# FFN paired gate/up projection: reordered weight stream, new bank assignment, and a vector-seeded PSUM accumulation for the last product bank

A Trainium2 kernel in Tile, reviewed for correctness before it was run.

## The reference

~~~python
import math
import jax, jax.numpy as jnp
from jax import lax
import numpy as np
D_MODEL = 2048
BATCH = 1
SEQ = 256
DEPTH = 2
N_A_LAYERS = DEPTH // 2
N_B_LAYERS = DEPTH - N_A_LAYERS
GLA_HEADS = 4
GLA_DK = D_MODEL // 2
GLA_DV = D_MODEL
GLA_HK = GLA_DK // GLA_HEADS
GLA_HV = GLA_DV // GLA_HEADS
GATE_RANK = 16
GATE_TAU = 16.0
GLA_CHUNK = 64
GLA_IN = 2 * GLA_DK + 2 * GLA_DV + GATE_RANK
DIFF_HEADS = 8
DIFF_HD = D_MODEL // DIFF_HEADS // 2
Q_BLOCK = 128
LAMBDA_INIT_STD = 0.1
REL_BUCKETS = 32
REL_MAX_EXACT = REL_BUCKETS // 2
REL_MAX_DIST = 128
D_FF = ((8 * D_MODEL // 3 + 255) // 256) * 256
EPS = 1e-6
kernel_name = "yoco_gla_diffattn_hybrid"
def rmsnorm(x, g):
    xf = x.astype(jnp.float32)
    y = xf * lax.rsqrt(jnp.mean(xf * xf, axis=-1, keepdims=True) + EPS)
    return (y * g.astype(jnp.float32)).astype(x.dtype)
def swiglu(h, w_gate_up, w_down):
    gate, up = jnp.split(h @ w_gate_up, 2, axis=-1)
    return (jax.nn.silu(gate) * up) @ w_down
def _to_chunks(t, n_heads, head_dim):
    b, s, _ = t.shape
    return t.reshape(b, s // GLA_CHUNK, GLA_CHUNK, n_heads, head_dim).transpose(0, 3, 1, 2, 4)
def gla_mixer(h, w_in, w_fgate, b_fgate, g_norm, w_out):
    b, s, _ = h.shape
    f32 = jnp.float32
    proj = h @ w_in
    q, k, v, r, g_lr = jnp.split(
        proj, [GLA_DK, 2 * GLA_DK, 2 * GLA_DK + GLA_DV, 2 * GLA_DK + 2 * GLA_DV], axis=-1)
    log_a = jax.nn.log_sigmoid((g_lr @ w_fgate + b_fgate).astype(f32)) / GATE_TAU
    q = _to_chunks(q.astype(f32), GLA_HEADS, GLA_HK) * (GLA_HK ** -0.5)
    k = _to_chunks(k.astype(f32), GLA_HEADS, GLA_HK)
    v = _to_chunks(v.astype(f32), GLA_HEADS, GLA_HV)
    bcum = jnp.cumsum(_to_chunks(log_a, GLA_HEADS, GLA_HK), axis=-2)
    b_last = bcum[..., -1:, :]
    q_dec = q * jnp.exp(bcum)
    k_inv = k * jnp.exp(-bcum)
    k_end = k * jnp.exp(b_last - bcum)
    causal = jnp.tril(jnp.ones((GLA_CHUNK, GLA_CHUNK), dtype=bool))
    att = jnp.where(causal, jnp.einsum('bhncd,bhnjd->bhncj', q_dec, k_inv), 0.0)
    o_intra = jnp.einsum('bhncj,bhnje->bhnce', att, v)
    def step(state, xs):
        qd, ke, vc, dec = xs
        o = jnp.einsum('bhcd,bhde->bhce', qd, state)
        state = dec[..., None] * state + jnp.einsum('bhcd,bhce->bhde', ke, vc)
        return state, o
    xs = (jnp.moveaxis(q_dec, 2, 0), jnp.moveaxis(k_end, 2, 0), jnp.moveaxis(v, 2, 0),
          jnp.moveaxis(jnp.exp(b_last[..., 0, :]), 2, 0))
    state0 = jnp.zeros((b, GLA_HEADS, GLA_HK, GLA_HV), f32)
    _, o_inter = lax.scan(step, state0, xs)
    o = o_intra + jnp.moveaxis(o_inter, 0, 2)
    o = o.transpose(0, 2, 3, 1, 4).reshape(b, s, GLA_HEADS, GLA_HV)
    gate = jax.nn.silu(r.astype(f32)).reshape(b, s, GLA_HEADS, GLA_HV)
    o = rmsnorm(o, g_norm) * gate
    return o.reshape(b, s, GLA_DV).astype(h.dtype) @ w_out
def t5_bucket(dist):
    n = jnp.maximum(dist, 0)
    nf = jnp.maximum(n, 1).astype(jnp.float32)
    large = REL_MAX_EXACT + (jnp.log(nf / REL_MAX_EXACT) / math.log(REL_MAX_DIST / REL_MAX_EXACT)
                             * (REL_BUCKETS - REL_MAX_EXACT)).astype(jnp.int32)
    large = jnp.minimum(large, REL_BUCKETS - 1)
    return jnp.where(n < REL_MAX_EXACT, n, large)
def shared_kv(x, kv_norm_g, w_kv):
    b, s, _ = x.shape
    k, v = jnp.split(rmsnorm(x, kv_norm_g) @ w_kv, 2, axis=-1)
    k = k.astype(jnp.float32).reshape(b, s, DIFF_HEADS, 2, DIFF_HD).transpose(0, 2, 3, 1, 4)
    v = v.astype(jnp.float32).reshape(b, s, DIFF_HEADS, 2 * DIFF_HD).transpose(0, 2, 1, 3)
    return k, v
def diff_mixer(h, k_sh, v_sh, rel_bias_table, w_q, lam_q1, lam_k1, lam_q2, lam_k2,
               subln_g, w_out, lambda_init):
    b, s, _ = h.shape
    f32 = jnp.float32
    q = (h @ w_q).astype(f32).reshape(b, s, DIFF_HEADS, 2, DIFF_HD) * (DIFF_HD ** -0.5)
    n_blk = s // Q_BLOCK
    q_blocks = q.reshape(b, n_blk, Q_BLOCK, DIFF_HEADS, 2, DIFF_HD).transpose(1, 0, 3, 4, 2, 5)
    lam = (jnp.exp(jnp.sum(lam_q1.astype(f32) * lam_k1.astype(f32)))
           - jnp.exp(jnp.sum(lam_q2.astype(f32) * lam_k2.astype(f32))) + lambda_init)
    table = rel_bias_table.astype(f32)
    k_pos = jnp.arange(s)
    def attend(args):
        qb, start = args
        scores = jnp.einsum('bhmqd,bhmkd->bhmqk', qb, k_sh)
        dist = (start + jnp.arange(Q_BLOCK))[:, None] - k_pos[None, :]
        bias = jnp.take(table, t5_bucket(dist), axis=0)
        scores = scores + jnp.transpose(bias, (2, 0, 1))[None, :, None]
        scores = jnp.where(dist >= 0, scores, -jnp.inf)
        p = jax.nn.softmax(scores, axis=-1)
        a = p[:, :, 0] - lam * p[:, :, 1]
        return jnp.einsum('bhqk,bhke->bhqe', a, v_sh)
    o = lax.map(attend, (q_blocks, jnp.arange(n_blk) * Q_BLOCK))
    o = o.transpose(1, 0, 3, 2, 4).reshape(b, s, DIFF_HEADS, 2 * DIFF_HD)
    o = rmsnorm(o, subln_g) * (1.0 - lambda_init)
    return o.reshape(b, s, D_MODEL).astype(h.dtype) @ w_out
def setup_inputs(seed: int = 0) -> dict:
    key = jax.random.key(seed)
    ks = jax.random.split(key, 24)
    f32 = jnp.float32
    def nrm(k, shape, scale):
        return jax.random.normal(k, shape, f32) * scale
    def gain(k, shape):
        return 1.0 + 0.05 * jax.random.normal(k, shape, f32)
    return {
        "x": nrm(ks[0], (BATCH, SEQ, D_MODEL), 1.0),
        "rel_bias_table": nrm(ks[1], (REL_BUCKETS, DIFF_HEADS), 0.5),
        "kv_norm_g": gain(ks[2], (D_MODEL,)),
        "w_kv": nrm(ks[3], (D_MODEL, 2 * D_MODEL), D_MODEL ** -0.5),
        "gla_w_in": nrm(ks[4], (N_A_LAYERS, D_MODEL, GLA_IN), D_MODEL ** -0.5),
        "gla_w_fgate": nrm(ks[5], (N_A_LAYERS, GATE_RANK, GLA_DK), GATE_RANK ** -0.5),
        "gla_b_fgate": nrm(ks[6], (N_A_LAYERS, GLA_DK), 0.1),
        "gla_norm_g": gain(ks[7], (N_A_LAYERS, GLA_HV)),
        "gla_w_out": nrm(ks[8], (N_A_LAYERS, GLA_DV, D_MODEL), GLA_DV ** -0.5),
        "diff_w_q": nrm(ks[9], (N_B_LAYERS, D_MODEL, D_MODEL), D_MODEL ** -0.5),
        "diff_lam_q1": nrm(ks[10], (N_B_LAYERS, DIFF_HD), LAMBDA_INIT_STD),
        "diff_lam_k1": nrm(ks[11], (N_B_LAYERS, DIFF_HD), LAMBDA_INIT_STD),
        "diff_lam_q2": nrm(ks[12], (N_B_LAYERS, DIFF_HD), LAMBDA_INIT_STD),
        "diff_lam_k2": nrm(ks[13], (N_B_LAYERS, DIFF_HD), LAMBDA_INIT_STD),
        "diff_subln_g": gain(ks[14], (N_B_LAYERS, 2 * DIFF_HD)),
        "diff_w_out": nrm(ks[15], (N_B_LAYERS, D_MODEL, D_MODEL), D_MODEL ** -0.5),
        "pre_mix_g": gain(ks[16], (DEPTH, D_MODEL)),
        "post_mix_g": gain(ks[17], (DEPTH, D_MODEL)),
        "pre_ffn_g": gain(ks[18], (DEPTH, D_MODEL)),
        "post_ffn_g": gain(ks[19], (DEPTH, D_MODEL)),
        "ffn_w_gate_up": nrm(ks[20], (DEPTH, D_MODEL, 2 * D_FF), D_MODEL ** -0.5),
        "ffn_w_down": nrm(ks[21], (DEPTH, D_FF, D_MODEL), D_FF ** -0.5),
    }
def reference(x, rel_bias_table, kv_norm_g, w_kv, gla_w_in, gla_w_fgate, gla_b_fgate,
              gla_norm_g, gla_w_out, diff_w_q, diff_lam_q1, diff_lam_k1, diff_lam_q2,
              diff_lam_k2, diff_subln_g, diff_w_out, pre_mix_g, post_mix_g, pre_ffn_g,
              post_ffn_g, ffn_w_gate_up, ffn_w_down):
    k_sh = None
    v_sh = None
    for i in range(DEPTH):
        h = rmsnorm(x, pre_mix_g[i])
        if i < N_A_LAYERS:
            mix = gla_mixer(h, gla_w_in[i], gla_w_fgate[i], gla_b_fgate[i],
                            gla_norm_g[i], gla_w_out[i])
        else:
            if i == N_A_LAYERS:
                k_sh, v_sh = shared_kv(x, kv_norm_g, w_kv)
            j = i - N_A_LAYERS
            lambda_init = 0.8 - 0.6 * math.exp(-0.3 * i)
            mix = diff_mixer(h, k_sh, v_sh, rel_bias_table, diff_w_q[j], diff_lam_q1[j],
                             diff_lam_k1[j], diff_lam_q2[j], diff_lam_k2[j], diff_subln_g[j],
                             diff_w_out[j], lambda_init)
        x = x + rmsnorm(mix, post_mix_g[i])
        f = swiglu(rmsnorm(x, pre_ffn_g[i]), ffn_w_gate_up[i], ffn_w_down[i])
        x = x + rmsnorm(f, post_ffn_g[i])
    return x
_drawn_inputs = setup_inputs
def setup_inputs(seed=0):
    import zlib
    import numpy as np
    out = dict(_drawn_inputs(seed))
    spreads = {}
    factors = {}
    for name, (base, spread) in spreads.items():
        noise = np.random.default_rng([zlib.crc32(name.encode()), seed]).standard_normal(out[name].shape)
        drawn = base * np.exp(spread * noise) if base else spread * noise
        out[name] = __import__('jax').numpy.asarray(drawn.astype(out[name].dtype))
    for name, factor in factors.items():
        out[name] = (out[name] * factor).astype(out[name].dtype)
    return out
~~~

## The kernel before

This version passed the check below.

Parts that the change does not touch are left out, as marked.

~~~python
import math
from contextlib import ExitStack, contextmanager
import numpy as np
import concourse.bass as bass
import concourse.tile as tile
from concourse import mybir
from concourse._compat import with_exitstack
from concourse.masks import make_identity
F32 = mybir.dt.float32
F32R = mybir.dt.float32r
U8 = mybir.dt.uint8
AF = mybir.ActivationFunctionType
ALU = mybir.AluOpType
AX = mybir.AxisListType
P = 128
D = 2048
SEQ = 256
KT = D // P
C = 512
D_FF = 5632
GLA_HEADS = 4
GLA_DK = 1024
GATE_RANK = 16
RANKS = 3 * GATE_RANK
GATE_TAU = 16.0
CHUNK = 64
DIFF_HEADS = 8
DIFF_HD = 128
REL_BUCKETS = 32
REL_MAX_EXACT = 16
REL_MAX_DIST = 128
EPS = 1e-6
NEG = -1.0e30
LAMBDA_INIT = 0.8 - 0.6 * math.exp(-0.3 * 1)
FF_GROUPS = ((0, 1), (2, 3), (4, 5), (6, 7), (8,), (9, 10))
FAST_MIX = (0, 2, 4, 6)
FAST_FFN = (0, 2, 3, 4, 5, 6)
FAST_SECOND = (0, 2, 4, 6)
FAST_OUT = (0, 2, 3, 5)
FAST_V = (0, 2, 4, 5)
SKEW, LAST_SKEW = 7, 8
CHAIN = (3, 4, 5, 6)
FIRST_X = {1: [(1, 0), (0, 1)], 3: [(1, 1)], 5: [(0, 2)], 7: [(1, 2)], 9: [(0, 3)], 11: [(1, 3)]}
NRAW, NRING = 5, 9
EARLY_BEHIND, LATE_BEHIND, DOWN_BEHIND, GATE_BEHIND = 3, 3, 0, 0
NEW_SUMS = ('w_g',)
V_BEGIN, V_EVERY, V_Q = 16, 3, 1
def ffn_pairs(c):
    return FAST_SECOND if c == 1 else FAST_FFN
def ffn_steps():
    steps, waiting = [], []
    for grp in FF_GROUPS:
        for n, c in enumerate(grp):
            steps.append(("up", c))
            if waiting and (n or len(grp) > 1):
                steps.append(waiting.pop(0))
        if len(grp) == 1:
            steps.append(waiting.pop(0))
            waiting.append(("down", grp, (0, 1, 2, 3)))
        else:
            steps.append(("down", grp, (0, 1)))
            waiting.append(("down", grp, (2, 3)))
    return steps + waiting
def down_order(grp, chunks):
    if len(grp) == 2 and chunks == (0, 1):
        return [(c, half + s) for half in (0, 2) for c in chunks for s in range(2)]
    return [(c, s) for c in chunks for s in range(2 * len(grp))]
def weight_stream():
    out = []
    def chunk(name, n, ns=8, s0=0):
        out.extend((name, (n, s0 + s), "plain") for s in range(ns))
    def block(name, n):
        out.extend((name, (n, s), "plain") for s in range(2))
    def duo(c1, c2, fast):
        for s in range(8):
            if s in fast:
                out.extend(("duo", (c1, c2, s), kind) for kind in ("a", "b", "c", "d"))
            else:
                out.extend((name, (n, s), "plain") for name, n in (c1, c2))
    def ffn(i):
        for kind, which, *chunks in ffn_steps():
            if kind == "down":
                out.extend((f"w_d{i}", (c, 2 * which[0] + s), "plain") for c, s in down_order(which, *chunks))
            elif which == 0:
                chunk(f"w_gu{i}", 0)
                chunk(f"w_gu{i}", 11)
            else:
                duo((f"w_gu{i}", which), (f"w_gu{i}", 11 + which), ffn_pairs(which))
    chunk("gla_w_r", 0)
    out.append(("gla_w_lr", (0, 0), "beside"))
    for h in range(GLA_HEADS):
        for name in ("gla_w_k", "gla_w_q"):
            block(name, 2 * h)
            block(name, 2 * h + 1)
    chunk("gla_w_v", 0)
    for h in range(1, GLA_HEADS):
        duo(("gla_w_v", h), ("gla_w_r", h), FAST_MIX)
    def middle_duo(name, fast):
        chunk(name, 0)
        duo((name, 1), (name, 2), fast)
        chunk(name, 3)
    middle_duo("gla_w_out", FAST_OUT)
    ffn(0)
    chunk("w_v", 0)
    chunk("w_v", 3)
    duo(("w_v", 1), ("w_v", 2), FAST_V)
    for name in ("w_k", "diff_w_q"):
        for n in range(KT):
            block(name, n)
    middle_duo("diff_w_out", FAST_OUT)
    ffn(1)
    return out
def load_list(stream):
    out = []
    for name, idx, kind in stream:
        if kind in ("plain", "beside"):
            out.append((name, idx))
        elif kind == "a":
            out.extend((name, (n, idx[2])) for name, n in idx[:2])
    return out
class Split:
    def __init__(self, tiles):
        self.tiles = tiles
    def part(self, kt, n, sl, which):
        tile, k = self.tiles[kt // 8], kt % 8
        return tile[:, k : k + n, which, sl]
    def hi(self, kt, sl=slice(None)):
        return self.part(kt, 1, sl, 0)[:, 0, :]
    def lo(self, kt, sl=slice(None)):
        return self.part(kt, 1, sl, 1)[:, 0, :]
    def tokens(self, kt, b):
        sl = slice(b * P, (b + 1) * P)
        return self.hi(kt, sl), self.lo(kt, sl)
    def both(self, kt):
        return self.tiles[kt // 8][:, kt % 8, :, :].rearrange("p w t -> p (w t)")
class Forms:
    def __init__(self, pairs, always, tile):
        self.pairs, self.tiles, self.d = pairs, [tile], None
        self.plain = [k for k in range(KT) if k // 2 not in always]
    def all(self, i, p):
        return self.tiles[i // 4][:, i % 4, p, :, :]
    def fast(self, i, which):
        return tuple(self.all(i, p)[:, which, :] for p in range(2))
    def diff(self, kt):
        return tuple(self.d[:, self.plain.index(kt), p, :] for p in range(2))
class Trunk:
    def __init__(self, ctx, tc, t):
        self.ctx, self.tc, self.nc, self.t = ctx, tc, tc.nc, t
        def pool(name, **kw):
            return ctx.enter_context(tc.tile_pool(name=name, bufs=1, **kw))
# ... lines 151 to 169 left out
        self.ident = self.const.tile([P, P], F32, tag="ident", name="ident")
# ... lines 171 to 173 left out
    def acc(self):
        return self.psum.tile([P, C], F32, tag="acc", name=self.uid("acc"), bufs=6)
    def tp(self):
        return self.psum.tile([P, 4, P], F32, tag="tp", name=self.uid("tp"), bufs=2)
    def scratch(self):
        return self.hs.tile([P, C], F32, tag="hs", name=self.uid("hs"), bufs=3)
    def stat(self, w=4):
        return self.const.tile([P, w], F32, tag=f"stat{w}", name=self.uid("st"), bufs=8)
    def keep(self, name, w=1):
        return self.const.tile([P, w], F32, tag=name, name=name)
    def whole(self, i, shape, name, dt=F32):
        return self.big.tile(shape, dt, tag=f"big{i}", name=name)
# ... lines 186 to 192 left out
    def defer(self, ticks, fn):
        self.later.append([ticks, fn])
    def tick(self):
        for e in self.later:
            e[0] -= 1
# ... lines 198 to 201 left out
    def load(self):
        name, idx = self.loads[self.n_dma]
        raw = self.ring.tile([P, 1024], F32, tag="raw", name=self.uid("raw"), bufs=NRAW)
# ... lines 205 to 212 left out
    def places(self, w):
        if w == 1024:
            return [self.ring.tile([P, w], F32R, tag=n, name=self.uid(n), bufs=NRING) for n in ("hi", "lo")]
# ... lines 216 to 220 left out
        return [pool.tile([P, w], F32R, tag=n + "5", name=self.uid(n), bufs=bufs) for n in ("hi", "lo")]
    def split_halves(self, src):
# ... lines 223 to 228 left out
        return hi, lo
    def split(self, src, gp=False):
        nc = self.nc
        w = src.shape[-1]
# ... lines 233 to 249 left out
    def sums(self):
        nc = self.nc
        r1, r2 = self.pending
        t2 = self.narrow[0].tile([P, C], F32, tag="sum", name=self.uid("sum"))
# ... lines 254 to 262 left out
    def convert_ffn(self, kind):
# ... lines 264 to 266 left out
        if kind == "b":
            r1, r2 = self.pending
            t1 = self.narrow[0].tile([P, C], F32, tag="sum", name=self.uid("sum"))
# ... lines 270 to 278 left out
    def convert(self):
# ... lines 280 to 286 left out
        elif self.stream[n][1][0][0][:3] in NEW_SUMS:
            self.subs[n] = self.convert_ffn(kind)
        elif kind == "a":
            self.pending = self.raw(), self.raw()
            self.subs[n] = self.split(self.pending[0])
        else:
            if kind == "b":
                self.sums()
            self.subs[n] = self.split(self.pending["cbd".index(kind)])
        self.n_conv += 1
    def pump(self):
        n = len(self.stream)
        while self.n_conv < min(n, self.n_free + NRING, self.n_take + self.cap):
            self.convert()
            while self.n_dma < min(len(self.loads), self.n_done + NRAW):
                self.load()
    def take(self, name, idx, kind="plain"):
        n = self.n_take
        assert self.stream[n] == (name, idx, kind), (self.stream[n], name, idx, kind)
# ... lines 306 to 308 left out
    @contextmanager
    def behind(self, ahead):
        made = [n for n in self.parts if n < self.n_take + ahead]
        if not made or not ahead:
            yield
            return
        cast, rest = self.parts[max(made)]
        with self.tc.issue_after(cast), self.tc.issue_after(rest):
            yield
    def free(self):
        self.n_free += 1
        self.cap += self.n_free >= 8
        self.pump()
    def mm_act(self, ps, aT, b, s, wp, ns, onto=False):
        nc = self.nc
        whi, wlo = wp
        for j in range(2):
            kt = 2 * s + j
            ah = aT.hi(kt, slice(b * P, (b + 1) * P))
            al = aT.lo(kt, slice(b * P, (b + 1) * P))
            rh = whi[:, j * C : (j + 1) * C]
            rl = wlo[:, j * C : (j + 1) * C]
            nc.tensor.matmul(ps, ah, rh, start=(kt == 0 and not onto), stop=False, skip_group_check=onto)
            nc.tensor.matmul(ps, ah, rl, start=False, stop=False, skip_group_check=onto)
            nc.tensor.matmul(ps, al, rh, start=False, stop=(kt == 2 * ns - 1), skip_group_check=onto)
    def chunk_act(self, aT, w, n, ns, evac, s0=0, head=0, tail=0, hook=None):
        ps = [self.acc(), self.acc()]
        subs = {}
        for s in range(head):
            subs[s] = self.take(w, (n, s0 + s))
            self.mm_act(ps[0], aT, 0, s, subs[s], ns)
            if hook:
                hook(s, 0)
            self.tick()
        for s in range(head):
            self.mm_act(ps[1], aT, 1, s, subs[s], ns)
            if hook:
                hook(s, 1)
            self.free()
            self.tick()
        for s in range(head, ns - tail):
            wp = self.take(w, (n, s0 + s))
            for b in range(2):
                self.mm_act(ps[b], aT, b, s, wp, ns)
                if s == ns - 1:
                    evac(b, ps[b])
                if hook:
                    hook(s, b)
                if b:
                    self.free()
                self.tick()
        if not tail:
            return
        for s in range(ns - tail, ns):
            subs[s] = self.take(w, (n, s0 + s))
            self.mm_act(ps[0], aT, 0, s, subs[s], ns)
            self.tick()
        evac(0, ps[0])
        for s in range(ns - tail, ns):
            self.mm_act(ps[1], aT, 1, s, subs[s], ns)
            self.free()
            self.tick()
        evac(1, ps[1])
    def down_act(self, aT, w, s0, order, ns, evac, skew=0, base=None):
        ps, taken = {}, {}
        def run(u, b):
            c, s = order[u]
            if c not in ps:
                ps[c] = [self.acc(), self.acc()]
                if base:
                    for i in range(2):
                        self.nc.scalar.copy(ps[c][i], base(c, i))
            if not b:
                taken[u] = self.take(w, (c, s0 + s))
            self.mm_act(ps[c][b], aT, b, s, taken[u], ns, base is not None)
            if s == ns - 1:
                evac(c, b, ps[c][b])
            if b:
                self.free()
            self.tick()
        n = len(order) - skew
        for u in range(n):
            run(u, 0)
            run(u, 1)
        for b in range(2):
            for u in range(n, len(order)):
                run(u, b)
    def triple(self, ps, a, w, j, first, last):
        nc = self.nc
        ah, al = a
        wh, wl = (t[:, j * C : (j + 1) * C] for t in w)
        nc.tensor.matmul(ps, ah, wh, start=first, stop=False)
        nc.tensor.matmul(ps, ah, wl, start=False, stop=False)
        nc.tensor.matmul(ps, al, wh, start=False, stop=last)
    def duo_act(self, aT, forms, fast, c1, c2, early, late):
        ps = [self.acc() for _ in range(6)] + [self.tp().rearrange("p j t -> p (j t)")]
        for s in range(8):
            k1, k2 = 2 * s, 2 * s + 1
            if s in fast:
                f = forms.pairs.index(s)
                plan = {
                    "a": ((0, (k1, 0)), (1, (k2, 0))),
                    "b": ((6, (f, 2)), (2, (f, 3))),
                    "c": ((4, (f, 0)), (3, (k2, 1))),
                    "d": ((5, (f, 1)),),
                }
                first, last = s == fast[0], s == fast[-1]
                for kind, prods in plan.items():
                    wp = self.take("duo", (c1, c2, s), kind)
                    for j, (bank, (i, which)) in enumerate(prods):
                        plain = kind == "a" or bank == 3
                        a = aT.tokens(i, which) if plain else forms.fast(i, which)
                        stop = last and bank in (0, 5, 6)
                        self.triple(ps[bank], a, wp, j, first, stop)
                    self.free()
                    if kind != "d":
                        self.tick()
                if last:
                    with self.behind(EARLY_BEHIND):
                        early(ps)
                continue
            for (w, n), pair in ((c1, ((1, 0), (3, 1))), (c2, ((4, 1), (2, 2)))):
                wp = self.take(w, (n, s))
                for bank, which in pair:
                    for j in range(2):
                        a = forms.diff(k1 + j) if which == 2 else aT.tokens(k1 + j, which)
                        self.triple(ps[bank], a, wp, j, False, s == 7 and j == 1)
                    if s == 7:
                        with self.behind(LATE_BEHIND):
                            late(bank, ps)
                    if bank in (2, 3):
                        self.free()
                    self.tick()
    def duo_apart(self, aT, forms, fast, chunks, early, late):
        ps = {}
        def add(bank, a, wp, j, last):
            first = bank not in ps
            if first:
                ps[bank] = self.acc() if bank < 6 else self.tp().rearrange("p j t -> p (j t)")
            self.triple(ps[bank], a, wp, j, first, last)
        for s in range(8):
            k1, k2 = 2 * s, 2 * s + 1
            if s not in fast:
                for (w, n), banks in zip(chunks, ((1, 3), (2, 7))):
                    wp = self.take(w, (n, s))
                    for b, bank in enumerate(banks):
                        for j in range(2):
                            add(bank, aT.tokens(k1 + j, b), wp, j, s == 7 and j == 1)
                        if b:
                            self.free()
                        if s == 7:
                            with self.behind(LATE_BEHIND):
                                late(bank, ps)
                        self.tick()
                continue
            f, last = forms.pairs.index(s), s == fast[-1]
            new = chunks[0][0][:3] in NEW_SUMS
            plan = {
                "a": ((0, aT.tokens(k1, 0)), (1, aT.tokens(k2, 0))),
                "b": ((6, forms.fast(f, 2)), (2, forms.fast(f, 3))),
                "c": ((5 if new else 4, forms.fast(f, 1 if new else 0)), (3, aT.tokens(k2, 1))),
                "d": ((4 if new else 5, forms.fast(f, 0 if new else 1)),),
            }
            for kind, prods in plan.items():
                wp = self.take("duo", (*chunks, s), kind)
                for j, (bank, a) in enumerate(prods):
                    add(bank, a, wp, j, last and bank in (0, 4, 5, 6))
                self.free()
                if kind != "d":
                    self.tick()
            if last:
                with self.behind(EARLY_BEHIND):
                    early(ps)
    def rest_of(self, forms, i, name):
        rest = self.whole(i, [P, KT, 2, P], name, F32R)
        m = 4 * max(len(forms.pairs) - 4, 0)
        if m:
            forms.tiles.append(rest[:, :m, :, :].rearrange("p (f w) h t -> p f h w t", w=4))
        n = m + len(forms.plain)
        forms.d = rest[:, m:n, :, :]
        rooms = self.narrow[2]
        room = rest[:, n : n + 4 * rooms, :, :].rearrange("p (r w) h t -> p r (w h t)", w=2)
        self.room = [(room[:, 2 * i, :], room[:, 2 * i + 1, :]) for i in range(rooms)]
    def build_forms(self, aT, forms, rooms):
# ... lines 493 to 495 left out
        def split(dst, src):
            hi, lo = dst
            nc.scalar.copy(hi, src)
            op(lo, src, hi.bitcast(F32), ALU.subtract)
        def fast_step(i):
            k1, temp = 2 * forms.pairs[i], rooms[i]
            hi, lo = (aT.part(k1, 2, slice(None), p).bitcast(F32) for p in range(2))
            r = temp[0].rearrange("p (k t) -> p k t", k=2)
            v = temp[1].rearrange("p (w t) -> p w t", w=4)
            op(r, hi, lo, ALU.add)
            a11, a21, a12, a22 = (r[:, k, b * P : (b + 1) * P] for k in range(2) for b in range(2))
            op(v[:, 2, :], a11, a21, ALU.subtract)
            op(v[:, 0, :], a21, a22, ALU.subtract)
            op(v[:, 1, :], v[:, 2, :], a22, ALU.add)
            op(v[:, 3, :], a12, v[:, 1, :], ALU.subtract)
# ... lines 511 to 569 left out
    def square(self, src, acc):
        junk = self.hs.tile([P, C], F32, tag="junk", name=self.uid("junk"), bufs=1)
        self.nc.scalar.activation(junk[:, : src.shape[-1]], src, AF.Square, accum_out=acc)
    def gain(self, vec, c):
        g = self.hs.tile([P, C], F32, tag="gain", name=self.uid("gain"), bufs=2)
# ... lines 575 to 577 left out
    def past(self, ins):
# ... lines 579 to 581 left out
        with self.tc.issue_after(ins):
            yield
    def scaled_T(self, dst, b, c, xc, gi, plain=None):
        nc = self.nc
        tp = self.tp()
# ... lines 587 to 611 left out
    def row_rstd(self, rs, name):
# ... lines 613 to 618 left out
        r = self.const.tile([P, SEQ], F32, tag="row_rstd", name=name)
# ... lines 620 to 634 left out
    def setup(self):
# ... lines 636 to 638 left out
        self.gcols = const.tile([P, 5 * KT], F32, tag="gcols", name="gcols")
# ... lines 640 to 654 left out
        self.ones = const.tile([P, P], F32, tag="ones", name="ones")
# ... lines 656 to 658 left out
        mh = const.tile([P, 1], F32, tag="mhalf", name="mhalf")
        nc.gpsimd.memset(mh, -0.5)
        self.mhalf = mh
        self.scan_mask = const.tile([P, C], F32, tag="scan_mask", name="scan_mask")
# ... lines 663 to 668 left out
        self.tri = const.tile([P, P], U8, tag="tri8", name="tri8")
        nc.vector.tensor_copy(self.tri, tri)
    def setup_diff(self):
        nc, t = self.nc, self.t
        const = self.const
        lv = const.tile([P, 4, P], F32, tag="scan_mask", name="lam_vecs")
        for i, name in enumerate(("q1", "k1", "q2", "k2")):
            nc.sync.dma_start(lv[:, i, :], t["diff_lam_" + name].partition_broadcast(P))
        st = const.tile([P, 8], F32, tag="lamst", name="lam_st")
# ... lines 678 to 687 left out
        tab = const.tile([REL_BUCKETS + 1, DIFF_HEADS], F32, tag="tab", name="tab")
# ... lines 689 to 694 left out
        self.bias_dram = self.dram.tile([DIFF_HEADS, P, 384], F32, tag="bias", name="bias_dram")
        vec = self.dram.tile([DIFF_HEADS, 384], F32, tag="bias_vec", name="bias_vec")
# ... lines 697 to 700 left out
        self.subg = const.tile([P, SEQ], F32, tag="subg", name="subg")
# ... lines 702 to 721 left out
    def gla_decays_2(self, e, decs, h, t1, t2):
# ... lines 723 to 734 left out
        decs[h] = self.const.tile([P, 8], F32, tag="dec", name=f"dec{h}", bufs=2)
# ... lines 736 to 797 left out
    def gla(self, gp, hT, rs):
        nc, t = self.nc, self.t
        self.bf = gp.tile([P, 8], F32, tag="bf", name="bf")
        gn = gp.tile([P, C], F32, tag="gnorm", name="gnorm")
# ... lines 802 to 805 left out
        def r_chunk(hook):
            sr = s5[:, :2, :]
            def gated(b, ps):
                nc.scalar.activation(sr[:, b, :], ps, AF.Silu, scale=rs[b])
                nc.vector.tensor_tensor(out=sr[:, b, :], in0=sr[:, b, :], in1=gn, op=ALU.mult)
# ... lines 811 to 849 left out
        ats = [gp.tile([P, 3, P], F32, tag=f"at{h}", name=f"at{h}") for h in range(GLA_HEADS)]
# ... lines 851 to 915 left out
        for h in range(1, GLA_HEADS):
            heads(h - 1)
            srs.append(self.gla_duo(hT, forms, h, s5, v, gn, rs))
        self.defer(1, lambda: [out_T(2, b) for b in range(2)])
        heads(3)
        return oT
    def gla_duo(self, hT, forms, h, s5, v, gn, rs):
        nc = self.nc
        sr = s5[:, 2 * (h % 2) : 2 * (h % 2) + 2, :]
        made = []
        def op(out, in0, in1, how):
            nc.vector.tensor_tensor(out=out, in0=in0, in1=in1, op=how)
        def early(ps):
            made.extend((self.scratch(), self.scratch()))
            w, x = made
            nc.scalar.copy(v[:, 0, :], ps[0])
            op(w, ps[5], v[:, 0, :], ALU.subtract)
            op(x, ps[6], w, ALU.subtract)
        def gated(b, src):
            nc.scalar.activation(sr[:, b, :], src, AF.Silu, scale=rs[b])
            self.defer(1, lambda: op(sr[:, b, :], sr[:, b, :], gn, ALU.mult))
        def late(bank, ps):
            w, x = made
            if bank == 1:
                op(v[:, 0, :], ps[1], v[:, 0, :], ALU.add)
                nc.scalar.activation(v[:, 0, :], v[:, 0, :], AF.Identity, scale=rs[0])
            elif bank == 3:
                op(v[:, 1, :], ps[3], x, ALU.add)
                nc.scalar.activation(v[:, 1, :], v[:, 1, :], AF.Identity, scale=rs[1])
            elif bank == 4:
                op(x, ps[4], x, ALU.subtract)
                op(w, ps[4], w, ALU.add)
                gated(1, x)
            else:
                op(w, ps[2], w, ALU.add)
                gated(0, w)
        self.duo_act(hT, forms, FAST_MIX, ("gla_w_v", h), ("gla_w_r", h), early, late)
        return sr
    def proj_out(self, aT, w, post, after, name, i, narrow, begin, reload_at, reload):
# ... lines 955 to 960 left out
        def op(out, in0, in1, how):
            nc.vector.tensor_tensor(out=out, in0=in0, in1=in1, op=how)
        def part(b, c):
            if not f:
                f.append(self.whole(5, [P, 2, D], name))
            return f[0][:, b, c * C : (c + 1) * C]
        def next_gain(c):
            gains[c] = self.gain(post, c)
        def form_steps():
            forms.tiles = [self.whole(i, [P, 4, 2, 4, P], f"{name}_fast", F32R)]
            self.rest_of(forms, i + 1, f"{name}_rest")
            rooms = [(part(0, 2 + i % 2), part(1, 2 + i % 2)) for i in range(6)]
            for j, step in enumerate(self.build_forms(aT, forms, rooms)[0]):
                self.defer(1 + 3 * j, step)
        def evac(c):
            def run(b, ps):
                op(part(b, c), ps, gains[c], ALU.mult)
                self.square(ps, ss[b][:, c : c + 1])
                if c == 3:
                    after(b, self.add_norm([part(b, i) for i in range(4)], b, ss[b]))
            return run
        self.defer(begin, form_steps)
        self.defer(reload_at, reload)
        self.defer(8, lambda: next_gain(1))
        self.chunk_act(aT, w, 0, 8, evac(0))
        self.defer(6, lambda: next_gain(2))
        made = []
        def early(ps):
            made.extend((self.scratch(), self.scratch()))
            v, y = made
            p1, x = part(0, 1), part(1, 1)
            nc.scalar.copy(p1, ps[0])
            op(v, ps[5], p1, ALU.subtract)
            op(x, ps[6], v, ALU.subtract)
            op(y, ps[4], x, ALU.subtract)
            op(v, ps[4], v, ALU.add)
        def late(bank, ps):
            b, c = {1: (0, 1), 3: (1, 1), 2: (0, 2), 7: (1, 2)}[bank]
            fc = part(b, c)
            op(fc, ps[bank], fc if c == 1 else made[b], ALU.add)
            self.square(fc, ss[b][:, c : c + 1])
            op(fc, fc, gains[c], ALU.mult)
        self.duo_apart(aT, forms, FAST_OUT, ((w, 1), (w, 2)), early, late)
        self.defer(5, lambda: next_gain(3))
        self.chunk_act(aT, w, 3, 8, self.urgent(evac(3)), tail=SKEW)
    def gated_duo(self, hT, forms, w, c, rs, new_sg):
        nc = self.nc
        made = []
        def op(out, in0, in1, how):
            nc.vector.tensor_tensor(out=out, in0=in0, in1=in1, op=how)
        def gated(b, up):
            sg = made[0]
            nc.vector.scalar_tensor_tensor(
                out=sg[:, b, :], in0=up, scalar=rs[b], in1=sg[:, b, :], op0=ALU.mult, op1=ALU.mult
            )
        def early(ps):
            made.extend((new_sg(), self.scratch(), self.scratch()))
            sg, v, y = made
            nc.scalar.copy(sg[:, 0, :], ps[0])
            op(v, ps[5], sg[:, 0, :], ALU.subtract)
            op(sg[:, 1, :], ps[6], v, ALU.subtract)
            op(y, ps[4], sg[:, 1, :], ALU.subtract)
            op(v, ps[4], v, ALU.add)
        def late(bank, ps):
            sg, v, y = made
            if bank in (1, 3):
                b = bank // 2
                op(sg[:, b, :], ps[bank], sg[:, b, :], ALU.add)
                nc.scalar.activation(sg[:, b, :], sg[:, b, :], AF.Silu, scale=rs[b])
            else:
                b, part = (0, v) if bank == 2 else (1, y)
                op(part, ps[bank], part, ALU.add)
                gated(b, part)
        self.duo_apart(hT, forms, ffn_pairs(c), ((w, c), (w, 11 + c)), early, late)
        return made[0]
    def ffn(self, fp, hT, rs, gi, wgu, wd, post, after, name, reload, side=None):
        nc = self.nc
        self.narrow, self.n_narrow = (fp, 2, 2), 0
        forms = Forms(FAST_FFN, range(8), self.whole(4, [P, 4, 2, 4, P], f"{name}_fast", F32R))
        self.rest_of(forms, 2 * gi + 1, f"{name}_rest")
        temp = self.whole(5, [P, 4, C], f"{name}_temp")
        rooms = [(temp[:, 2 * (i % 2), :], temp[:, 2 * (i % 2) + 1, :]) for i in range(len(FAST_FFN) + 1)]
        steps = sum(self.build_forms(hT, forms, rooms), [])
        ss = [self.stat(), self.stat()]
        gTs, gains = {}, {}
        first, last = FF_GROUPS[0], FF_GROUPS[-1]
        def gate_T(sg, c):
            grp = next(g for g in FF_GROUPS if c in g)
            if c == grp[0]:
                gTs[grp] = Split([self.whole(2 * gi, [P, KT // 2, 2, SEQ], f"{name}_gT{c}", F32R)])
            for b in range(2):
                with self.behind(GATE_BEHIND):
                    self.split_T(gTs[grp], 4 * grp.index(c), sg[:, b, :], b)
        def new_sg():
            return fp.tile([P, 2, C], F32, tag="sg", name=self.uid("sg"))
        def gated_first():
            sg = new_sg()
            def evac_gate(b, ps):
                nc.scalar.activation(sg[:, b, :], ps, AF.Silu, scale=rs[b])
            def evac_up(b, ps):
                nc.vector.scalar_tensor_tensor(
                    out=sg[:, b, :], in0=ps, scalar=rs[b], in1=sg[:, b, :], op0=ALU.mult, op1=ALU.mult
                )
            self.chunk_act(hT, wgu, 0, 8, evac_gate, head=SKEW)
            for j, step in enumerate(steps):
                self.defer(2 * j + 1, step)
            self.chunk_act(hT, wgu, 11, 8, evac_up)
            return sg
        def evac(grp, c, b, ps):
            fc = part(c, b)
            if grp != last:
                nc.scalar.copy(fc, ps)
                return
            self.square(ps, ss[b][:, c : c + 1])
            nc.vector.tensor_tensor(out=fc, in0=ps, in1=gains[c], op=ALU.mult)
            if c == 3:
                after(b, self.add_norm([part(i, b) for i in range(4)], b, ss[b]))
        def part(c, b):
            return f[0][:, b, c * C : (c + 1) * C]
        f = []
        plan = ffn_steps()
        for n, (kind, which, *chunks) in enumerate(plan):
            if kind == "up":
                sg = self.gated_duo(hT, forms, wgu, which, rs, new_sg) if which else gated_first()
                follow = plan[n + 1]
                wait = 4
                if follow[0] == "down" and which not in follow[1]:
                    wait = 2 * len(down_order(*follow[1:])) + 1
                self.defer(wait, lambda sg=sg, c=which: gate_T(sg, c))
                continue
            chunks, skew = chunks[0], 0
            if not f:
                f.append(self.whole(5, [P, 2, D], name))
                if side:
                    self.defer(5, side)
            if which == last:
                if chunks[0] == 0:
                    reload()
                else:
                    skew = LAST_SKEW
                for c in chunks:
                    gains[c] = self.gain(post, c)
            def done(c, b, ps, grp=which):
                if skew:
                    self.urgent(evac)(grp, c, b, ps)
                else:
                    with self.behind(DOWN_BEHIND):
                        evac(grp, c, b, ps)
            base = None if which == first else part
            self.down_act(gTs[which], wd, 2 * which[0], down_order(which, chunks), 2 * len(which), done, skew, base)
    def values(self, vp, aT, rs, i, steps, every):
        nc = self.nc
        v = self.whole(5, [P, 2, D], "v_sh")
        forms = Forms(FAST_V, range(8), None)
        self.narrow, self.n_narrow = (vp, 3, 0), 0
        def part(b, c):
            return v[:, b, c * C : (c + 1) * C]
        def op(out, in0, in1, how):
            nc.vector.tensor_tensor(out=out, in0=in0, in1=in1, op=how)
        def form_steps():
            forms.tiles = [self.whole(i, [P, 4, 2, 4, P], "v_fast", F32R)]
            rooms = [(part(0, 1 + n % 2), part(1, 1 + n % 2)) for n in range(5)]
            for n, step in enumerate(self.build_forms(aT, forms, rooms)[0]):
                self.defer(1 + V_EVERY * n, step)
        def evac(c):
            def run(b, ps):
                nc.scalar.activation(part(b, c), ps, AF.Identity, scale=rs[b])
            return run
        self.defer(V_BEGIN, form_steps)
        self.chunk_act(aT, "w_v", 0, 8, evac(0), head=SKEW)
        made = []
        def early(ps):
            made.extend((self.scratch(), self.scratch()))
            u, y = made
            p1, x = part(0, 1), part(1, 1)
            nc.scalar.copy(p1, ps[0])
            op(u, ps[5], p1, ALU.subtract)
            op(x, ps[6], u, ALU.subtract)
            op(y, ps[4], x, ALU.subtract)
            op(u, ps[4], u, ALU.add)
        def late(bank, ps):
            b, c = {1: (0, 1), 3: (1, 1), 2: (0, 2), 7: (1, 2)}[bank]
            vc = part(b, c)
# ... lines 1144 to 1152 left out
    def diff_stages(self, dp, oT, q, kT, v, h):
        nc = self.nc
        ctx = {}
        bias = dp.tile([P, SEQ], F32, tag="bias", name=f"bias{h}")
        src = self.bias_dram[h]
        nc.sync.dma_start(bias, bass.AP(tensor=src.tensor, offset=src.offset + 127, ap=[[383, P], [1, SEQ]]))
        def scores():
            ctx["s"] = []
            for b in range(2):
# ... lines 1162 to 1168 left out
                s = dp.tile([P, 2, n], F32, tag=f"s{b}", name=f"s{h}_{b}")
# ... lines 1170 to 1189 left out
        def a_T():
# ... lines 1191 to 1194 left out
            ctx["aT"] = dp.tile([P, 3, P], F32, tag="aT", name=f"aT{h}")
# ... lines 1196 to 1225 left out
        for subs, fn in ((3, scores), (6, combine), (9, a_T), (11, att_v), (13, normed), (14, out_T)):
            self.defer(subs, self.urgent(fn) if h == DIFF_HEADS - 1 else fn)
    def norm_to(self, dst, gi, rs, name, plain=None):
        def after(b, xs):
            xc = []
# ... lines 1231 to 1237 left out
    def run(self):
# ... lines 1239 to 1247 left out
        with tc.tile_pool(name="gla", bufs=1) as gp:
            oT = self.gla(gp, hT, rs)
            rs = []
            x_mix0 = self.dram.tile([2, P, D], F32, tag="x_mix0", name="x_mix0")
            hT = Split([])
            norm = self.norm_to(hT, 1, rs, "rs_ffn0_")
            def stored(b, xs, hT=hT, norm=norm):
                hT.tiles = hT.tiles or self.pair(0, "h_ffn0").tiles
                norm(b, xs)
# ... lines 1257 to 1261 left out
        x_dram = self.dram.tile([2, P, D], F32, tag="x_dram", name="x_dram")
        hkv, rs_kv = [], []
        with tc.tile_pool(name="ffn0", bufs=1) as fp:
# ... lines 1265 to 1278 left out
        with tc.tile_pool(name="values", bufs=1) as vp:
            v = self.values(vp, hkv[0], rs_kv, 2, q_steps, 1)
        with tc.tile_pool(name="diff", bufs=1) as dp:
# ... lines 1282 to 1294 left out
            for h in range(DIFF_HEADS):
                q = dp.tile([P, 2, SEQ], F32, tag="q", name=f"q{h}", bufs=2)
# ... lines 1297 to 1308 left out
            x_mix1 = self.dram.tile([2, P, D], F32, tag="x_mix1", name="x_mix1")
# ... lines 1310 to 1318 left out
        with tc.tile_pool(name="ffn1", bufs=1) as fp:
# ... lines 1320 to 1385 left out
def kernel(**inputs):
# ... lines 1387 to 1391 left out
    for name, a in _layout(inputs).items():
        a = np.ascontiguousarray(a)
        arrays[f"in_{name}_dram"] = a
        tensors[name] = nc.dram_tensor(
            f"in_{name}_dram", a.shape, mybir.dt.from_np(a.dtype), kind="ExternalInput"
        ).ap()
    tensors["out"] = nc.dram_tensor("out_0_dram", (SEQ, D), F32, kind="ExternalOutput").ap()
# ... lines 1399 to 1403 left out
~~~

## The change

The paired gate/up projection of both FFN layers gets its own routine, `duo_seeded`, in place of `duo_apart`. The up weights of the non-fast steps are held back until the fast steps have finished. `early` then writes the combined partial sum for the second token block straight into bank 7, and the remaining up products accumulate onto it. This drops one scratch tile and one vector add per pair. Bank 7 moves into the `acc` set so that its written-bits are already set, and bank 2 takes its place in `tp`.

~~~diff
--- before.py
+++ after.py
@@ -71,9 +71,16 @@
         out.extend((name, (n, s0 + s), "plain") for s in range(ns))
     def block(name, n):
         out.extend((name, (n, s), "plain") for s in range(2))
     def duo(c1, c2, fast):
+        apart = c1[0][:4] == "w_gu"
+        kept = [s for s in range(7) if s not in fast] if apart else []
         for s in range(8):
+            if s == 7:
+                out.extend((c2[0], (c2[1], s), "plain") for s in kept)
+            if s in kept:
+                out.append((c1[0], (c1[1], s), "plain"))
+                continue
             if s in fast:
                 out.extend(("duo", (c1, c2, s), kind) for kind in ("a", "b", "c", "d"))
             else:
                 out.extend((name, (n, s), "plain") for name, n in (c1, c2))
@@ -392,15 +399,74 @@
             run(u, 1)
         for b in range(2):
             for u in range(n, len(order)):
                 run(u, b)
-    def triple(self, ps, a, w, j, first, last):
+    def duo_seeded(self, aT, forms, fast, chunks, early, late):
+        ps, held = {}, []
+        (w1, n1), (w2, n2) = chunks
+        def bank_of(bank):
+            if bank not in ps:
+                ps[bank] = self.tp().rearrange("p j t -> p (j t)") if bank in (2, 6) else self.acc()
+                return True
+            return False
+        def add(bank, a, wp, j, last, onto=False):
+            first = bank_of(bank)
+            self.triple(ps[bank], a, wp, j, first and not onto, last, onto)
+        def plain(bank, s, b, wp, last, onto=False):
+            for j in range(2):
+                add(bank, aT.tokens(2 * s + j, b), wp, j, last and j == 1, onto)
+            if last:
+                with self.behind(LATE_BEHIND):
+                    late(bank, ps)
+            self.tick()
+        for s in range(7):
+            k1, k2 = 2 * s, 2 * s + 1
+            if s not in fast:
+                wp = self.take(w1, (n1, s))
+                for b, bank in enumerate((1, 3)):
+                    plain(bank, s, b, wp, False)
+                self.free()
+                held.append(s)
+                continue
+            f, last = forms.pairs.index(s), s == fast[-1]
+            plan = {
+                "a": ((0, aT.tokens(k1, 0)), (1, aT.tokens(k2, 0))),
+                "b": ((6, forms.fast(f, 2)), (2, forms.fast(f, 3))),
+                "c": ((5, forms.fast(f, 1)), (3, aT.tokens(k2, 1))),
+                "d": ((4, forms.fast(f, 0)),),
+            }
+            for kind, prods in plan.items():
+                wp = self.take("duo", (*chunks, s), kind)
+                for j, (bank, a) in enumerate(prods):
+                    add(bank, a, wp, j, last and bank in (0, 4, 5, 6))
+                self.free()
+                if kind != "d":
+                    self.tick()
+            if last:
+                bank_of(7)
+                with self.behind(EARLY_BEHIND):
+                    early(ps)
+        kept = [(s, self.take(w2, (n2, s))) for s in held]
+        for s, wp in kept:
+            plain(2, s, 0, wp, False)
+        wp = self.take(w1, (n1, 7))
+        for b, bank in enumerate((1, 3)):
+            plain(bank, 7, b, wp, True)
+        for s, wp2 in kept:
+            plain(7, s, 1, wp2, False, True)
+            self.free()
+        self.free()
+        wp = self.take(w2, (n2, 7))
+        plain(2, 7, 0, wp, True)
+        plain(7, 7, 1, wp, True, True)
+        self.free()
+    def triple(self, ps, a, w, j, first, last, onto=False):
         nc = self.nc
         ah, al = a
         wh, wl = (t[:, j * C : (j + 1) * C] for t in w)
-        nc.tensor.matmul(ps, ah, wh, start=first, stop=False)
-        nc.tensor.matmul(ps, ah, wl, start=False, stop=False)
-        nc.tensor.matmul(ps, al, wh, start=False, stop=last)
+        nc.tensor.matmul(ps, ah, wh, start=first, stop=False, skip_group_check=onto)
+        nc.tensor.matmul(ps, ah, wl, start=False, stop=False, skip_group_check=onto)
+        nc.tensor.matmul(ps, al, wh, start=False, stop=last, skip_group_check=onto)
     def duo_act(self, aT, forms, fast, c1, c2, early, late):
         ps = [self.acc() for _ in range(6)] + [self.tp().rearrange("p j t -> p (j t)")]
         for s in range(8):
             k1, k2 = 2 * s, 2 * s + 1
@@ -1013,26 +1079,27 @@
             nc.vector.scalar_tensor_tensor(
                 out=sg[:, b, :], in0=up, scalar=rs[b], in1=sg[:, b, :], op0=ALU.mult, op1=ALU.mult
             )
         def early(ps):
-            made.extend((new_sg(), self.scratch(), self.scratch()))
-            sg, v, y = made
+            made.extend((new_sg(), self.scratch()))
+            sg, v = made
             nc.scalar.copy(sg[:, 0, :], ps[0])
             op(v, ps[5], sg[:, 0, :], ALU.subtract)
             op(sg[:, 1, :], ps[6], v, ALU.subtract)
-            op(y, ps[4], sg[:, 1, :], ALU.subtract)
+            op(ps[7], ps[4], sg[:, 1, :], ALU.subtract)
             op(v, ps[4], v, ALU.add)
         def late(bank, ps):
-            sg, v, y = made
+            sg, v = made
             if bank in (1, 3):
                 b = bank // 2
                 op(sg[:, b, :], ps[bank], sg[:, b, :], ALU.add)
                 nc.scalar.activation(sg[:, b, :], sg[:, b, :], AF.Silu, scale=rs[b])
+            elif bank == 2:
+                op(v, ps[bank], v, ALU.add)
+                gated(0, v)
             else:
-                b, part = (0, v) if bank == 2 else (1, y)
-                op(part, ps[bank], part, ALU.add)
-                gated(b, part)
-        self.duo_apart(hT, forms, ffn_pairs(c), ((w, c), (w, 11 + c)), early, late)
+                gated(1, ps[bank])
+        self.duo_seeded(hT, forms, ffn_pairs(c), ((w, c), (w, 11 + c)), early, late)
         return made[0]
     def ffn(self, fp, hT, rs, gi, wgu, wd, post, after, name, reload, side=None):
         nc = self.nc
         self.narrow, self.n_narrow = (fp, 2, 2), 0
~~~

## The check

The check is the build for the chip, then a run in the instruction-level simulator with its race detector on. The run must end, and the outputs must be finite and agree with the reference within bounds. The ways it can end:

A. it passes
B. a data race: two accesses to the same memory (SBUF, PSUM or DRAM) that nothing orders, a PSUM bank conflict among them
C. a semaphore race: a wait that different increments can meet, or an increment or clear that is not ordered with a wait and can change what the wait sees
D. deadlock or hang: instructions wait on each other for ever, whether the build finds the cycle, the simulator stops, or the run times out
E. NaN or inf turns up in an output or on the way
F. wrong values: finite, but they differ from the reference by more than the check allows
G. a read of memory that was never written or still holds another tile's data, or an access out of bounds
H. the build refuses the kernel: no space, an operand or instruction that the hardware rules do not allow, or a check of the builder such as low-precision accumulation
I. the chip stops the program with an error

## The review, before the run

**Weight stream.** For `w_gu` pairs, `duo` now emits only c1 at each kept step, then all kept c2 entries, then (c1, 7) and (c2, 7). `duo_seeded` takes them in that order: `self.take(w1, (n1, s))`, then `kept`, then `(n1, 7)`, then `(n2, 7)`. The `take` assertion therefore holds. `FAST_SECOND` gives kept steps 1, 3, 5 and `FAST_FFN` gives step 1. At most three kept tiles plus (c1, 7) are held at once, against `NRING = 9`. Each take has one `free`. Other duos have `kept = []` and are unchanged.

**Seeded bank 7.** A VectorE write leaves the PSUM written-bits as they are (the Trainium skill's page on PSUM). Each `acc` slot was last filled by full 512-column matmul groups, so its bits are set and `start=False` accumulates. `down_act` already relies on this with `base`. The seed `op(ps[7], ps[4], sg[:, 1, :], ...)` has one PSUM input and an fp32 output, which is legal. Tile orders the seed before the matmuls because both write the same tile.

**`acc` count.** Banks 0, 1, 5, 3, 4, 7 make six tiles for six slots. Bank 7 is first written in `early`. Safe.

**Algebra.** `v` and the bank 7 seed equal the old `v` and `y`. The mapping of c/d to banks 5 and 4 matches the `new` branch of `duo_apart`. Safe.

**`tp` slots.** This place deserves the least trust. There are two slots (`bufs=2`). `duo_apart` used `tp` for banks 6 and 7, and bank 7 was first written at s = 1 with the w2 weights. `duo_seeded` uses `tp` for `bank in (2, 6)`, and kind "b" of s = 0 writes both. From that point no `tp` slot is free until `early` has read bank 6 or `late` has read bank 2.

Another `tp` user in the FFN is `gate_T`, deferred by `self.defer(wait, ...)`. The body of `split_T` is not shown. It must transpose through PSUM, though, and `acc` and `tp` fill all eight banks. In the old code `acc` was already full by then, so it must use `tp`.

The step order is U0 U1 D U2 D U3 and so on.
- After U2, U4, U6, U8 and U9 the wait is 2·8 + 1 = 17. `gate_T` then fires on the first tick of the next duo, after "a" and before "b". Its transposes precede banks 6 and 2. Safe.
- After U1, U3, U5, U7 and U10 it fires inside a down step, which uses only `acc`. Safe.
- After U0 the next step is U1, a duo, so `wait = 4`. The ticks in U1 are a = 1, b = 2, c = 3, none for d, then bank 1 at s = 1 = 4. `gate_T(0)` therefore comes after banks 6 and 2 in `tp` order.

In the old code bank 7 was still unwritten at that tick, so `gate_T(0)` used the second slot. Now it must wait for bank 6 or bank 2 to be released.

The `sg` tile closes the loop. `fp.tile([P, 2, C], F32, tag="sg", ...)` sits in a pool with `bufs=1`, so there is one slot:
1. `gate_T(0)` reads U0's `sg` and needs a `tp` slot.
2. Bank 6 is released after `op(sg[:, 1, :], ps[6], v, ALU.subtract)`, which writes U1's `sg`.
3. U1's `sg` needs the slot of U0's `sg`, which is held until `gate_T(0)` has read it.
4. Bank 2 is no way out: `late(2)` needs `v`, and `v` is computed from U1's `sg[:, 0, :]`.

Reordering other ready work does not help, because tiles of one tag keep their code order. The cycle occurs in the first FFN, and slot allocation should find it at build time.

**Races and semaphores.** Tile generates all the waits. No hand-written semaphore or raw access is added.

Chances: A 7%, B 1%, C 1%, D 86%, E 1%, F 2%, G 1%, H 1%, I 0%.

Forecast: D

## The result

The version deadlocked.

~~~text
DeadlockException: Deadlock detected!
Tile gain_1871_9472 (needed by I-9473, InstDMACopy from kernel.py::641) is waiting for a slot of tag 'gain' of pool 'hs' (bufs=2); all of that tag's slots are held by gain_1835_9290, gain_1836_9292.
Tile x_ffn0_9287 (needed by I-9288, InstDMACopy from kernel.py::1314) is waiting for a slot of tag 'big4' of pool 'big' (bufs=1); all of that tag's slots are held by f_ffn0_fast_3648.
Tile tp_757_4141 (needed by I-4142, InstMatmult from kernel.py::616) is waiting for a slot of tag 'tp' of pool 'psum' (bufs=2); all of that tag's slots are held by tp_743_4093, tp_744_4097.
Tile sg_799_4334 (needed by I-4336, InstTensorCopy from kernel.py::1085) is waiting for a slot of tag 'sg' of pool 'ffn0' (bufs=1); all of that tag's slots are held by sg_673_3653.
Tile hi_804_4393 (needed by I-4395, InstTensorCopy from kernel.py::241) is waiting for a slot of tag 'hi' of pool 'ring' (bufs=9); all of that tag's slots are held by hi_771_4231, hi_774_4243, hi_777_4255, hi_783_4282, hi_786_4294, hi_789_4306, hi_792_4318, hi_795_4327, hi_801_4381.
Tile raw_806_4397 (needed by I-4398, InstDMACopy from kernel.py::212) is waiting for a slot of tag 'raw' of pool 'ring' (bufs=5); all of that tag's slots are held by raw_788_4298, raw_791_4310, raw_794_4322, raw_797_4331, raw_803_4385.
If the tiles on a line above must be live at the same time, raise bufs= for their tag or give some of them another tag.
  line 1466, in kernel: with _tile.TileContext(nc, schedule_with_timeline_sim=True) as tc:
~~~

## The repair

A later version passed the same check. Against the failing version:

~~~diff
--- before.py
+++ after.py
@@ -1144,19 +1144,19 @@
                 after(b, self.add_norm([part(i, b) for i in range(4)], b, ss[b]))
         def part(c, b):
             return f[0][:, b, c * C : (c + 1) * C]
         f = []
         plan = ffn_steps()
         for n, (kind, which, *chunks) in enumerate(plan):
             if kind == "up":
                 sg = self.gated_duo(hT, forms, wgu, which, rs, new_sg) if which else gated_first()
                 follow = plan[n + 1]
-                wait = 4
+                wait = 4 if which else 1
                 if follow[0] == "down" and which not in follow[1]:
                     wait = 2 * len(down_order(*follow[1:])) + 1
                 self.defer(wait, lambda sg=sg, c=which: gate_T(sg, c))
                 continue
             chunks, skew = chunks[0], 0
             if not f:
                 f.append(self.whole(5, [P, 2, D], name))
                 if side:
                     self.defer(5, side)
~~~

## Why

**The fault.** Three lines meet in the first FFN. `duo_seeded` puts two banks in `tp`: `if bank in (2, 6)`. Its kind "b" of the first fast step writes both, `(6, forms.fast(f, 2)), (2, forms.fast(f, 3))`. The unchanged line `wait = 4` then places the transposes of chunk 0 after them.

`up 0` is the only up step followed directly by another up step, so its `gate_T` always fires inside `up 1`. There the ticks are: a = 1, b = 2, c = 3, none for d, and bank 1 at s = 1 = 4. `gate_T(0)` therefore comes after banks 6 and 2.

**Code order, with the tool's names.**
1. `sg_673_3653` is made shortly after `f_ffn0_fast_3648`. It is the `sg` of `up 0` and holds the only `sg` slot.
2. `tp_743_4093` and `tp_744_4097` hold both `tp` slots. They are banks 6 and 2 of `up 1`. Their numbers lie four apart, which fits one tile and one triple.
3. `tp_757_4141` wants a `tp` slot. Line 616 is line 550 of the earlier file, in a part left out; by its place in the order, and since the repair moves only `gate_T(0)`, it is taken to belong to that call.
4. `sg_799_4334` wants the `sg` slot. Counted from the diff's header, line 1085 is `nc.scalar.copy(sg[:, 0, :], ps[0])` in `early`.

**The cycle.**
- The transposes (3) wait for bank 6 or bank 2 to be released (2).
- Bank 6 is released after `op(sg[:, 1, :], ps[6], v, ALU.subtract)`. Bank 2 is released after `late(2)`, which needs `v`. Both come after the copy into the new `sg` (4).
- That `sg` waits for the old one (1).
- The old one is held until `gate_T(0)` has read it, which is (3).

Tiles of one tag keep their code order, so reordering cannot break the ring.

`duo_apart` passed with the same `wait = 4`. Bank 2 was in `acc`, and bank 7, the second `tp` tile, was first written after banks 1 and 3 of s = 1. At tick 4 one `tp` slot was still free for the transposes.

**The other lines of the message.** The `hi`, `raw`, `gain` and `big4` waiters all carry higher numbers than 4334. They read as consequences. For example, each kept `wp2` is freed only after its bank 7 matmuls, which wait for the seed in `early`. The message alone does not prove this for each of them, but the repair touches none of those tags.

**The repair.** Its one changed line is `wait = 4 if which else 1`. For `up 0` the transposes now fire on the first tick of `up 1`, after kind "a", which writes only banks 0 and 1 in `acc`. `gate_T(0)` thus comes ahead of banks 6 and 2 in `tp` order and reads only a finished `sg`. Its slots come free, and so does the old `sg`. This removes the cycle rather than hiding it.

Other chunks keep their waits. They fire either inside a down step whose own banks are all in `acc` (4), or on the first tick of the next duo (17).

The weight stream, the seeded bank 7 and `skip_group_check` stay as they were and pass, so none of them fails the check by itself.

**Not settled.** A second `sg` slot would also cut the ring on paper, but whether it fits in space is not shown (not run). What the earlier transposes cost or gain in time is not shown either.

## On a chip

The build stops with `DeadlockException` as the `TileContext` closes, so no program reaches a chip. The cycle is nevertheless a real one between data and buffers in the kernel's order, with one `sg` buffer and two `tp` buffers, and not an over-strict rule of the checker; this rests on the code and the tool message, and no chip run is shown.

## The review in hindsight

The review was right in letter and cause. The deciding step was the tick count: "The ticks in U1 are a = 1, b = 2, c = 3, none for d, then bank 1 at s = 1 = 4." It puts `gate_T(0)` behind both new `tp` banks. The review then closed the ring through the single `sg` slot and shut the way out through bank 2 by noting that `v` depends on the new `sg`.

The message agrees with the slot links: `tp` held twice, `sg` held once, in pool `ffn0`. Without seeing `split_T`, the review inferred that it uses `tp`, from the full set of banks and from `acc` being already full at that point in the old code. It also went through the other chunks and found their waits safe; the repair, which changes only chunk 0, agrees.

## What to carry to other kernels

When a change moves a tile to another tag, or has it first written earlier, list every other user of that tag in code order, deferred callbacks included, and count their ticks. A callback tuned to a gap in the old order may now stand behind tiles that cannot be released until it has run. Follow each blocked tile through what releases its holder, above all through tags with one slot. The cure may be to move the callback ahead of the new holders, as here, rather than to add slots.
